# Pooling and state-space block followed by top-16 expert retrieval and normalization

A Trainium2 kernel in raw Bass, and a series of changes to it. Each change is traced through the code, then its result is given.

The kernel takes 1024 tokens in four superchunks of 256. The sync queue streams weight blocks through a ring of four buffers. The tensor engine multiplies them into PSUM banks, the scalar engine evacuates banks and applies activations, and the vector engine does the scan, top-k and normalization arithmetic. In the steady loop the front of superchunk c + 1 is woven with the expert stage of superchunk c, whose rows the GpSimd queue gathers into eight row buffers. Counting semaphores order the engines; several begin with a head start that stands for buffers free at the outset, and `dve.drain()` orders dependent vector instructions.

## The inputs

The reference program's inputs, by name, type and shape:

~~~text
x: float32 [1, 1024, 1024]
w_in: float32 [1, 1024, 9248]
pool_w: float32 [1, 4, 256, 256]
pool_scale: float32 [1, 1024]
conv_w: float32 [1, 4, 4096]
conv_b: float32 [1, 4096]
dt_bias: float32 [1, 32]
a_log: float32 [1, 32]
d_skip: float32 [1, 32]
ssm_norm_w: float32 [1, 2048]
ssm_out: float32 [1, 2048, 1024]
w_out: float32 [1, 1024, 1024]
ln1_g: float32 [1, 1024]
ln1_b: float32 [1, 1024]
w_q: float32 [1, 1024, 2048]
sub_keys: float32 [1, 2, 128, 128]
expert_u: float32 [1, 16384, 1024]
expert_v: float32 [1, 16384, 1024]
ln2_g: float32 [1, 1024]
ln2_b: float32 [1, 1024]
~~~

## The kernel

This version passes the check below. Parts that the changes do not touch are left out, as marked.

~~~python
from contextlib import ExitStack
import concourse.bass as bass
from concourse import mybir
ALU = mybir.AluOpType
ACT = mybir.ActivationFunctionType
AX = mybir.AxisListType
F32 = mybir.dt.float32
U32 = mybir.dt.uint32
ds = bass.ds
P = 128
SEQ = 1024
D = 1024
KD = D // P
T = 256
NT = T // P
NC = SEQ // T
WINDOWS = (2, 4, 8, 16)
HALO = 16
INNER = 2 * D
HEADS = 32
HD = 64
GROUPS = 8
HG = HEADS // GROUPS
GW = HG * HD
TAPS = 4
PH = 8
KEYS = 128
TOPK = 16
UNITS = NT * PH
NCAND = sum(TOPK // (i + 1) for i in range(TOPK))
ALPHA = 2.0 ** 0.25
EPS = 1e-5
NEG = -1e30
LOWEST = -3.4028234663852886e38
RING = 4
AJ = 4
BA, BC, BW, BD = 8 * AJ, 12, 4, 8
BLOCKS = BA + BC + BW + BD
MA, MC, MW, MD = 8, 8, 4, 8
MAINS = AJ * MA + MC + MW + MD
TA, TW, TD = 6, 4, 8
TURNS = AJ * TA + TW + TD
ROWS = 8
def build(nc, x, xt, wblocks, wdt, poolw, pscale, convw, convb, dtb, alog, dskip, normw,
          ln1g, ln1b, ln2g, ln2b, subkt, eu, ev, out):
    with ExitStack() as ctx:
        def sb(name, shape, dt=F32):
            return ctx.enter_context(nc.sbuf_tensor(name, shape, dt))
        def pb(name):
            return ctx.enter_context(nc.psum_tensor(name, [P, 512], F32))
        def sem(name):
            return ctx.enter_context(nc.semaphore(name))
# ... lines 53 to 63 left out
        lng1, lnb1 = sb("lng1", [P, D]), sb("lnb1", [P, D])
        lng2, lnb2 = sb("lng2", [P, D]), sb("lnb2", [P, D])
        cw = sb("cw", [P, AJ * 4 * 2, TAPS])
        cbias = sb("cbias", [P, AJ * 4 * 2])
# ... lines 68 to 82 left out
        BT, CT = sb("BT", [P, 2, T]), sb("CT", [P, 2, T])
# ... lines 84 to 100 left out
        NTH = NT * HEADS
# ... lines 102 to 151 left out
        turn_free = sem("turn_free")
        conv_raw, conv_out, conv_act = sem("conv_raw"), sem("conv_out"), sem("conv_act")
        pool_raw, pool_done = sem("pool_raw"), sem("pool_done")
        dt_proj, dt_abs, dt_exp, dt_u, dt_ln = (sem(n) for n in ("dt_proj", "dt_abs", "dt_exp", "dt_u", "dt_ln"))
        adt_ready, acum_ready, dec_in, dec_ready = (sem(n) for n in ("adt_ready", "acum_ready", "dec_in", "dec_ready"))
        adtc_ready = sem("adtc_ready")
        l_ready, lexp_ready = sem("l_ready"), sem("lexp_ready")
        cb_ready, m_done = sem("cb_ready"), sem("m_done")
        y_ready, y_free, st_ready, st_used = sem("y_ready"), sem("y_free"), sem("st_ready"), sem("st_used")
        rms_in, rms_sqrt, rms_rstd = sem("rms_in"), sem("rms_sqrt"), sem("rms_rstd")
        yn_ready = sem("yn_ready")
        pair_merged = sem("pair_merged")
        ln1_var, ln1_std, h_ready = sem("ln1_var"), sem("ln1_std"), sem("h_ready")
        topk_done = sem("topk_done")
        sm_in, sm_exp = sem("sm_in"), sem("sm_exp")
        idx_ready = sem("idx_ready")
        row_ready = [sem(f"row_ready{r}") for r in range(ROWS)]
        row_free = sem("row_free")
        gelu_ready = sem("gelu_ready")
        ln2_var, ln2_std, out_ready, out_done = (sem(n) for n in ("ln2_var", "ln2_std", "out_ready", "out_done"))
        BANKS = 2
        CONV = 2
        TURNED = 3
        LEXP = STATE = 1
        NCONST = 12
        def spread(ap, n):
            s = list(ap.shape)
            return ap.unsqueeze(len(s)).to_broadcast(s + [n])
        def heads(table, t, j, gg):
            return table[:, ds(t * HEADS + j * 2 * HG + gg * HG, HG)]
        def weave(slots, front, per_slot=1):
            for _ in slots:
                for _ in range(per_slot):
                    next(front, None)
            for _ in front:
                pass
        def emptied(eng, c, m):
            eng.wait_ge(main_free, c * MAINS + m + BANKS)
        def unturned(eng, c, m):
            eng.wait_ge(turn_free, c * TURNS + m + BANKS)
        block = ctx.enter_context(nc.Block())
        @block.sync
        def _(sp):
            for dst_, src in ((wdt_s[:, :, :], wdt), (subk[:, :, :], subkt), (cw[:, :, :], convw),
                              (cbias[:, :], convb), (psc[:, :], pscale), (nw[:, :], normw),
                              (dtb_s[:, :], dtb.to_broadcast([P, HEADS])),
                              (a_s[:, :], alog.to_broadcast([P, HEADS])),
                              (dsk[:, :], dskip.to_broadcast([P, HEADS])),
                              (lng1[:, :], ln1g.to_broadcast([P, D])), (lnb1[:, :], ln1b.to_broadcast([P, D])),
                              (lng2[:, :], ln2g.to_broadcast([P, D]))):
                sp.dma_start(dst_, src).then_inc(const_dma, 16)
            def load_blocks(c, b):
                for r in range(RING):
                    sp.wait_ge(block_done, c * BLOCKS + b + r + 1)
                    sp.dma_start(ring[r][:, :, :], wblocks[ds(b + r, 1), :, :].rearrange("o p (k n) -> (o p) k n", k=KD)
                                 ).then_inc(w_ready[r], 16)
            def load_xt(c):
                sp.dma_start(xT[:, :, :], xt[:, :, ds(c * T, T)]).then_inc(xt_ready, 16)
            def superchunk(c):
                with sp.Fori(0, AJ) as j:
                    load_blocks(c, j * 8)
                    sp.wait_ge(turn_ready, c * TURNS + (j - 1) * TA + 4 + TURNED)
                    sp.dma_start(pw[:, :, :], poolw[ds(j, 1), :, :, :].rearrange("o p k n -> (o p) k n")
                                 ).then_inc(pw_ready, 16)
                    load_blocks(c, j * 8 + 4)
                with sp.Fori(0, 2) as m:
                    load_blocks(c, BA + m * 4)
                sp.wait_ge(turn_ready, c * TURNS + AJ * TA + TURNED)
                sp.dma_start(xres, x[ds(c * T, T), :].rearrange("(t p) d -> p t d", p=P)).then_inc(xres_ready, 16)
                with sp.Fori(0, 4) as m:
                    load_blocks(c, BA + 8 + m * 4)
            load_xt(0)
            with sp.Fori(0, NC - 1) as c:
                superchunk(c)
                load_xt(c + 1)
            superchunk(NC - 1)
        @block.gpsimd
        def _(pool):
            pool.memset(ones[:, :], 1.0).then_inc(const_made, 1)
            pool.memset(mask[:, :, :], 0.0).then_inc(const_made, 1)
            pool.wait_ge(const_dma, 16 * NCONST)
            pool.memset(ident[:, :], 0.0).then_inc(const_made, 1)
            pool.wait_ge(const_made, 3)
            pool.affine_select(out=ident[:, :], in_=ident[:, :], compare_op=ALU.not_equal, fill=1.0, base=0,
                               pattern=[[1, P]], channel_multiplier=-1).then_inc(const_made, 1)
            pool.affine_select(out=upper[:, :], in_=ones[:, :], compare_op=ALU.is_ge, fill=0.0, base=0,
                               pattern=[[1, P]], channel_multiplier=-1).then_inc(const_made, 1)
            pool.affine_select(out=mask[:, :, :], in_=mask[:, :, :], compare_op=ALU.is_ge, fill=NEG, base=0,
                               pattern=[[0, HG], [1, P]], channel_multiplier=-1).then_inc(const_made, 1)
            pool.iota(iota[:, :], pattern=[[1, NCAND]], base=0, channel_multiplier=0,
                      allow_small_or_imprecise_dtypes=True).then_inc(const_made, 1)
            for w in range(4):
                pool.iota(pfix[:, w, :], pattern=[[1, 16]], base=1, channel_multiplier=0,
                          allow_small_or_imprecise_dtypes=True).then_inc(const_made, 1)
            count = pool.alloc_register("gathers_issued")
            pool.reg_mov(count, 1)
            with pool.Fori(0, NC * UNITS // 2) as pair:
                for b in range(2):
                    for table in (eu, ev):
                        for k in range(TOPK):
                            n = pool.snap(count)
                            if table is eu and k == 0:
                                pool.wait_ge(idx_ready, pair * 2 + b + 1)
                            pool.wait_ge(row_free, n)
                            pool.reg_add(count, count, 1)
                            pool.indirect_dma_start(rows[k % ROWS][:, :], None, table,
                                                    bass.IndirectOffsetOnAxis(ap=icur[b][:, k:k + 1], axis=0)
                                                    ).then_inc(row_ready[k % ROWS], 16)
        @block.tensor
        def _(pe):
            def block_in(c, turns, n):
                pe.wait_ge(w_ready[n % RING], (c * (BLOCKS // RING) + turns + n // RING + 1) * 16)
                return ring[n % RING]
            def bank(c, m, n):
                pe.wait_ge(main_free, c * MAINS + m + n + 1)
                return main[n % 2]
            def turn_bank(c, m, n):
                pe.wait_ge(turn_free, c * TURNS + m + n + 1)
                return turn[n % 2]
            def channels(dst_, w, src):
                for ct in range(2):
                    for k in range(KD):
                        last = pe.matmul(dst_[:, ct * T:(ct + 1) * T], w[:, k, ct * P:(ct + 1) * P], src[:, k, :],
                                         start=(k == 0), stop=(k == KD - 1))
                return last
            def tokens(dst_, w, src):
                for t in range(NT):
                    for k in range(KD):
                        last = pe.matmul(dst_[:, t * 256:(t + 1) * 256], src[:, k, t * P:(t + 1) * P], w[:, k, :],
                                         start=(k == 0), stop=(k == KD - 1))
                return last
            def dt_stage(c):
                pe.wait_ge(st_used, c * 4 * AJ + STATE)
                for t in range(NT):
                    for k in range(KD):
                        last = pe.matmul(stbank[:, 256 + t * HEADS:256 + (t + 1) * HEADS], xT[:, k, t * P:(t + 1) * P],
                                         wdt_s[:, k, :], start=(k == 0), stop=(k == KD - 1))
                last.then_inc(dt_proj, 1)
                pe.wait_ge(adt_ready, c + 1)
                pe.matmul(stbank[:, 320:320 + NTH], upper[:, :], adt[:, :], start=True, stop=True)
                pe.matmul(stbank[:, 384:384 + NTH], ones[:, :], adt[:, :], start=True, stop=True).then_inc(acum_ready, 1)
            def scan_scores(c, j, s):
                t, gg = s // 2, s % 2
                n = c * 4 * AJ + j * 4 + s
                pe.wait_ge(m_done, n + 2)
                pe.matmul(cbbank[:, 0:P], BT[:, gg, t * P:(t + 1) * P], CT[:, gg, t * P:(t + 1) * P],
                          start=True, stop=True).then_inc(cb_ready, 1)
                pe.wait_ge(lexp_ready, n + LEXP)
                pe.matmul(lbank[:, :], ident[:, :], mask[:, :, :].rearrange("p h l -> p (h l)"), start=True, stop=False,
                          skip_group_check=True)
                for h in range(HG):
                    last = pe.matmul(lbank[:, h * P:(h + 1) * P],
                                     adtc[:, t, gg * HG + h:gg * HG + h + 1].to_broadcast([P, P]), upper[:, :],
                                     start=False, stop=(h == HG - 1), skip_group_check=True)
                last.then_inc(l_ready, 1)
            def scan_outputs(c, j, s):
                t, gg = s // 2, s % 2
                n = c * 4 * AJ + j * 4 + s
                pe.wait_ge(m_done, n + 3)
                pe.wait_ge(y_free, n + 1)
                if s >= 2:
                    pe.wait_ge(st_used, n - 1 + STATE)
                pe.matmul(ybank[:, GW:2 * GW], CT[:, gg, t * P:(t + 1) * P],
                          state[:, ds(j * 2 * GW + gg * GW, GW)], start=True, stop=True)
                for h in range(HG):
                    last = pe.matmul(ybank[:, h * HD:(h + 1) * HD], mm[:, s % 2, h, :],
                                     xd[:, s % 2, h * HD:(h + 1) * HD], start=True, stop=True)
                last.then_inc(y_ready, 1)
                pe.wait_ge(st_used, n + STATE)
                pe.matmul(stbank[:, 0:GW], btok[:, t, gg * P:(gg + 1) * P], xdd[:, s % 2, :],
                          start=True, stop=True).then_inc(st_ready, 1)
            def front(c):
                pe.wait_ge(xt_ready, (c + 1) * 16)
                dt_stage(c)
                with pe.Fori(0, AJ) as j:
                    for n in range(8):
                        w = block_in(c, j * (8 // RING), n)
                        dst_ = bank(c, j * MA, n)
                        last = (tokens if n in (4, 5) else channels)(dst_, w, xT)
                        last.then_inc(block_done, 1)
                    conv0 = c * 4 * AJ + j * 4 + CONV
                    pe.wait_ge(conv_act, conv0 + 2)
                    for t in range(NT):
                        dst_ = turn_bank(c, j * TA, t)
                        for ct in range(4):
                            last = pe.transpose(dst_[:, ct * P:(ct + 1) * P], xs[:, ct, t * P:(t + 1) * P], ident[:, :])
                        last.then_inc(turn_ready, 1)
                    pe.wait_ge(conv_act, conv0 + 4)
                    dst_ = turn_bank(c, j * TA, 2)
                    for t in range(NT):
                        for ct in range(2):
# ... lines 343 to 393 left out
                with pe.Fori(0, 2) as i:
                    def query(hh):
                        w = block_in(c, (BA + BC + BW) // RING + i, hh)
                        dst_ = bank(c, AJ * MA + MC + MW + i * 4, hh)
                        channels(dst_, w, hT).then_inc(block_done, 1)
# ... lines 399 to 409 left out
                    for hh in range(4):
                        if hh < 3:
                            query(hh + 1)
                        score(hh)
            pe.sem_inc(block_done, RING)
            pe.sem_inc(turn_ready, TURNED)
            pe.wait_ge(const_dma, 16 * NCONST)
            pe.wait_ge(const_made, 11)
            pe.wait_ge(dve_ready, 1)
            with pe.Fori(0, NC) as c:
                front(c)
        @block.scalar
        def _(act):
            def filled(c, blocks, m):
                act.wait_ge(block_done, c * BLOCKS + blocks + RING)
                return main[m % 2]
            def turned(c, m, n):
                act.wait_ge(turn_ready, c * TURNS + m + n + 1 + TURNED)
                return turn[n % 2]
            def silu_conv(c, j, n):
                act.wait_ge(conv_out, c * 4 * AJ + j * 4 + n + 1 + CONV)
                dst_ = (xs[:, 0:2, :], xs[:, 2:4, :], BT[:, :, :], CT[:, :, :])[n]
                act.activation(dst_, cout[:, n % 2, :, :], ACT.Silu).then_inc(conv_act, 1)
# ... lines 433 to 440 left out
            def front_dt(c):
                act.wait_ge(dt_abs, c + 1)
                act.activation(dte[:, :], dte[:, :], ACT.Exp).then_inc(dt_exp, 1)
                act.wait_ge(dt_u, c + 1)
                act.activation(dtl[:, :], dtu[:, :], ACT.Ln).then_inc(dt_ln, 1)
                act.wait_ge(dec_in, c + 1)
                act.activation(dst[:, :], dst[:, :], ACT.Exp)
                act.activation(eacum[:, :], stbank[:, 320:320 + NTH], ACT.Exp)
                act.activation(cdec[:, :], stbank[:, 384:384 + NTH], ACT.Exp).then_inc(dec_ready, 1)
            def front_a1(c, j):
                raw_conv(c, j, 0)
                raw_conv(c, j, 1)
                silu_conv(c, j, 0)
                raw_conv(c, j, 2)
                silu_conv(c, j, 1)
                raw_conv(c, j, 3)
# ... lines 457 to 481 left out
            def decays(c, j, s):
                n = c * 4 * AJ + j * 4 + s
                act.wait_ge(l_ready, n + 1)
                act.wait_ge(m_done, n + 1)
                t, gg = s // 2, s % 2
                for h in range(HG):
                    last = act.activation(lexp[:, s % 2, h, :], lbank[:, h * P:(h + 1) * P], ACT.Exp,
                                          bias=nacum[:, ds(t * HEADS + j * 2 * HG + gg * HG + h, 1)])
                last.then_inc(lexp_ready, 1)
            def front_a4(c, j):
                for s in range(4):
# ... lines 493 to 507 left out
            def front_pair(c, q):
                if q >= 2:
                    act.wait_ge(pair_merged, c * 4 + q - 1)
                flat = lexp[:, q % 2, :, :].rearrange("p a b -> p (a b)")
                act.activation(flat, filled(c, BA + 3 * q + 1, 0)[:, :], ACT.Sigmoid).then_inc(main_free, 1)
                flat = mm[:, q % 2, :, :].rearrange("p a b -> p (a b)")
                act.copy(flat, filled(c, BA + 3 * q + 3, 1)[:, :]).then_inc(main_free, 1)
# ... lines 515 to 523 left out
            def front_d(c, i, half):
                def query(hh):
                    src = filled(c, BA + BC + BW + i * 4 + hh + 1, hh)[:, :].rearrange("p (a t) -> p a t", a=2)
                    act.copy(qT[:, hh % 2, :, :], src).then_inc(main_free, 1)
                def score(hh):
                    src = turned(c, AJ * TA + TW + i * 4, hh)[:, :].rearrange("p (a n) -> p a n", a=4)
                    act.wait_ge(topk_done, c * PH + i * 4 + hh + 1)
                    act.copy(ssb[:, hh % 2, :, :], src).then_inc(turn_free, 1)
                if half == 0:
                    query(0)
                    query(1)
                    score(0)
                    query(2)
                    score(1)
                elif half == 1:
                    query(3)
                    score(2)
                    score(3)
                elif half == 3:
                    act.wait_ge(sm_in, c * 2 + i + 1)
                    act.activation(bex, bex, ACT.Exp).then_inc(sm_exp, 1)
            def gelu(c, u, b):
                act.wait_ge(row_free, (c * UNITS + u) * 2 * TOPK + TOPK + ROWS)
                act.activation(hgel[:, b, :], hdot[:, b, :], ACT.Gelu).then_inc(gelu_ready, 1)
            def finish_tile(c, t):
                act.wait_ge(ln2_var, c * NT + t + 1)
                act.activation(pstd[:, :], pstd[:, :], ACT.Sqrt).then_inc(ln2_std, 1)
                act.wait_ge(out_ready, c * NT + t + 1)
                act.dma_start(out[ds(c * T + t * P, P), :], acc[:, :]).then_inc(out_done, 16)
            def superchunk(cf, cp):
                if cf is not None:
                    front_dt(cf)
                with act.Fori(0, AJ) as j:
                    if cf is not None:
                        front_a1(cf, j)
                    if cp is not None:
                        gelu(cp, j * 2, 0)
                    if cf is not None:
                        front_a2(cf, j)
                        front_a3(cf, j)
                    if cp is not None:
                        gelu(cp, j * 2 + 1, 1)
                    if cf is not None:
                        front_a4(cf, j)
                if cp is not None:
                    finish_tile(cp, 0)
                for i in range(2):
                    if cf is not None:
                        front_pair(cf, 2 * i)
                    if cp is not None:
                        gelu(cp, 8 + i, i)
                    if cf is not None:
                        front_pair(cf, 2 * i + 1)
                if cf is not None:
                    front_w(cf)
                if cp is not None:
                    gelu(cp, 10, 0)
                    gelu(cp, 11, 1)
                with act.Fori(0, 2) as i:
                    for b in range(2):
                        if cf is not None:
                            front_d(cf, i, 2 * b)
                        if cp is not None:
                            gelu(cp, 12 + i * 2 + b, b)
                        if cf is not None:
                            front_d(cf, i, 2 * b + 1)
                if cp is not None:
                    finish_tile(cp, 1)
            act.dma_start(lnb2[:, :], ln2b.to_broadcast([P, D])).then_inc(out_done, 16)
            act.sem_inc(main_free, BANKS)
            act.sem_inc(turn_free, BANKS)
            act.sem_inc(lexp_ready, LEXP)
            act.sem_inc(conv_act, CONV)
            act.wait_ge(const_dma, 16 * NCONST)
            act.activation(a_s[:, :], a_s[:, :], ACT.Exp).then_inc(a_made, 1)
            act.wait_ge(dve_ready, 1)
            superchunk(0, None)
            with act.Fori(0, NC - 1) as c:
                superchunk(c + 1, c)
            superchunk(None, NC - 1)
            act.wait_ge(out_done, 16 * (NC * NT + 1))
        @block.vector
        def _(dve):
            def front_dt(c):
                dve.wait_ge(dt_proj, c + 1)
                dve.tensor_tensor(dtv[:, :].rearrange("p (t h) -> p t h", t=NT),
                                  stbank[:, 256:256 + NTH].rearrange("p (t h) -> p t h", t=NT),
                                  dtb_s[:, :].unsqueeze(1).to_broadcast([P, NT, HEADS]), ALU.add)
                dve.drain()
                dve.tensor_scalar(dtu[:, :], dtv[:, :], -1.0, None, ALU.mult)
                dve.drain()
                dve.tensor_tensor(dte[:, :], dtv[:, :], dtu[:, :], ALU.min).then_inc(dt_abs, 1)
                dve.wait_ge(dt_exp, c + 1)
                dve.tensor_scalar(dtu[:, :], dte[:, :], 1.0, None, ALU.add).then_inc(dt_u, 1)
                dve.drain()
                dve.tensor_scalar(dt_[:, :], dtu[:, :], -1.0, None, ALU.add)
                dve.reciprocal(adt[:, :], dtu[:, :])
                dve.drain()
                dve.tensor_tensor(dte[:, :], dte[:, :], dt_[:, :], ALU.subtract)
                dve.drain()
                dve.tensor_tensor(dte[:, :], dte[:, :], adt[:, :], ALU.mult)
                dve.drain()
                dve.wait_ge(dt_ln, c + 1)
                dve.tensor_tensor(dtl[:, :], dtl[:, :], dte[:, :], ALU.add)
                dve.drain()
                dve.scalar_tensor_tensor(out=dt_[:, :], in0=dtv[:, :], scalar=0.0, in1=dtl[:, :],
                                         op0=ALU.max, op1=ALU.add)
                dve.drain()
                dve.tensor_tensor(adt[:, :].rearrange("p (t h) -> p t h", t=NT),
                                  dt_[:, :].rearrange("p (t h) -> p t h", t=NT),
                                  a_s[:, :].unsqueeze(1).to_broadcast([P, NT, HEADS]), ALU.mult).then_inc(adt_ready, 1)
                dve.wait_ge(acum_ready, c + 1)
                dve.tensor_scalar(nacum[:, :], stbank[:, 320:320 + NTH], -1.0, None, ALU.mult)
                dve.drain()
                dve.tensor_tensor(dst[:, :], stbank[:, 384:384 + NTH], nacum[:, :], ALU.add).then_inc(dec_in, 1)
                dve.wait_ge(dec_ready, c + 1)
                dve.tensor_tensor(dst[:, :], dst[:, :], dt_[:, :], ALU.mult)
                dve.drain()
# ... lines 642 to 659 left out
            def pooling(c, j, first):
                dve.wait_ge(pool_raw, c * AJ + j + 1)
                E = HALO + T
                src, dst_, reach = praw, psa, 1
                for w in range(4):
# ... lines 665 to 668 left out
                    if first:
                        fixed = yt1[:, 0:32].rearrange("p (a t) -> p a t", a=2)
                        dve.tensor_tensor(fixed, dst_[:, :, HALO:HALO + 16],
                                          pfix[:, w, :].unsqueeze(1).to_broadcast([P, 2, 16]), ALU.mult)
                        dve.drain()
                        spans = ((fixed, slice(0, 16)), (dst_[:, :, HALO + 16:E], slice(16, T)))
# ... lines 675 to 683 left out
                        else:
                            last = dve.scalar_tensor_tensor(out=o, in0=s, scalar=coef, in1=o,
                                                            op0=ALU.mult, op1=ALU.add)
                    if w == 3:
                        last.then_inc(pool_done, 1)
                    dve.drain()
                    src, dst_, reach = dst_, (psb if dst_ is psa else psa), 2 * reach
                    yield
            def merge_pool(c, j):
                unturned(dve, c, j * TA + 4)
                dve.tensor_tensor(merged[:, ds(j * 2, 2), :], asb, gps, ALU.mult)
                yield
            def scan_pre(c, j, s):
                t, gg = s // 2, s % 2
                n = c * 4 * AJ + j * 4 + s
                xv = xtok[:, t, gg * GW:(gg + 1) * GW].rearrange("p (h d) -> p h d", h=HG)
                dve.tensor_tensor(xd[:, s % 2, :].rearrange("p (h d) -> p h d", h=HG), xv,
                                  spread(heads(dt_, t, j, gg), HD), ALU.mult)
                dve.tensor_tensor(xdd[:, s % 2, :].rearrange("p (h d) -> p h d", h=HG), xv,
                                  spread(heads(dst, t, j, gg), HD), ALU.mult)
                yield
                dve.wait_ge(cb_ready, n + 1)
                dve.wait_ge(lexp_ready, n + 1 + LEXP)
                dve.tensor_tensor(mm[:, s % 2, :, :], lexp[:, s % 2, :, :],
                                  cbbank[:, 0:P].unsqueeze(1).to_broadcast([P, HG, P]), ALU.mult).then_inc(m_done, 1)
                yield
            def scan_post(c, j, s):
                t, gg = s // 2, s % 2
                n = c * 4 * AJ + j * 4 + s
                xv = xtok[:, t, gg * GW:(gg + 1) * GW].rearrange("p (h d) -> p h d", h=HG)
                y3 = yt1[:, :].rearrange("p (h d) -> p h d", h=HG)
                dve.drain()
                dve.tensor_tensor(yt2[:, :].rearrange("p (h d) -> p h d", h=HG), xv,
                                  spread(dsk[:, ds(j * 2 * HG + gg * HG, HG)], HD), ALU.mult)
                st = state[:, ds(j * 2 * GW + gg * GW, GW)]
                dve.wait_ge(y_ready, n + 1)
                dve.tensor_tensor(y3, ybank[:, GW:2 * GW].rearrange("p (h d) -> p h d", h=HG),
                                  spread(heads(eacum, t, j, gg), HD), ALU.mult)
                dve.tensor_tensor(st.rearrange("p (h d) -> p h d", h=HG), st.rearrange("p (h d) -> p h d", h=HG),
                                  spread(heads(cdec, t, j, gg), HD), ALU.mult)
                dve.drain()
                dve.tensor_tensor(yt1[:, :], yt1[:, :], ybank[:, 0:GW], ALU.add).then_inc(y_free, 1)
                dve.wait_ge(st_ready, n + 1)
                dve.tensor_tensor(st, st, stbank[:, 0:GW], ALU.add).then_inc(st_used, 1)
                yield
                dve.drain()
# ... lines 730 to 736 left out
            def rms_scale(c, j):
                dve.drain()
                dve.tensor_scalar(rms[:, :], rms[:, :], 1.0 / GW, EPS, ALU.mult, ALU.add).then_inc(rms_in, 1)
                yield
                dve.wait_ge(rms_sqrt, c * AJ + j + 1)
                dve.reciprocal(rmsr[:, :], rms[:, :]).then_inc(rms_rstd, 1)
                yield
            def front_a1(c, j):
                yield from conv(c, j, 0)
                yield from conv(c, j, 1)
            def front_a2(c, j, first):
                yield from conv(c, j, 2)
                yield from conv(c, j, 3)
                yield from pooling(c, j, first)
# ... lines 751 to 820 left out
            def candidates():
# ... lines 822 to 826 left out
                for src, dst_ in ((tm, cand), (tf, candi)):
                    at = 0
                    for a in range(5):
                        n = TOPK // (a + 1)
                        dve.tensor_tensor(dst_[:, :, at:at + n], src[:, :, 1, 0:n],
                                          src[:, :, 0, a:a + 1].to_broadcast([P, 8, n]), ALU.add)
                        at += n
                    for a in range(5, 8):
                        dve.tensor_tensor(dst_[:, :, at:at + 2], src[:, :, 1, 0:2],
                                          src[:, :, 0, a:a + 1].to_broadcast([P, 8, 2]), ALU.add)
                        at += 2
                    dve.tensor_tensor(dst_[:, :, at:at + 8], src[:, :, 0, 8:16],
                                      src[:, :, 1, 0:1].to_broadcast([P, 8, 8]), ALU.add)
                    yield
                dve.drain()
# ... lines 842 to 845 left out
                    dve.max_index(pos[:, u, 0:8], bm[:, u, 0:8], s)
                    dve.match_replace(cnext, bm[:, u, 0:8], s, LOWEST)
                    dve.drain()
                    dve.max(bm[:, u, 8:16], cnext)
                    dve.drain()
                    dve.max_index(pos[:, u, 8:16], bm[:, u, 8:16], cnext)
                    if u % 2:
                        yield
                dve.drain()
                dve.tensor_copy(posf, pos[:, :, :])
                dve.tensor_tensor(bex, bm, bm[:, :, 0:1].to_broadcast([P, 8, TOPK]), ALU.subtract).then_inc(sm_in, 1)
                dve.drain()
                yield
            def choose(c, i):
                for u in range(8):
                    dve.tensor_tensor(sel1, iota[:, :].unsqueeze(1).to_broadcast([P, TOPK, NCAND]),
                                      spread(posf[:, u, :], NCAND), ALU.is_equal)
                    dve.drain()
                    dve.tensor_tensor(sel1, sel1, candi[:, u, :].unsqueeze(1).to_broadcast([P, TOPK, NCAND]), ALU.mult)
                    dve.drain()
                    yield
                    dve.tensor_reduce(self_[:, u, :], sel1, AX.X, ALU.add)
                    dve.drain()
                    yield
                dve.wait_ge(sm_exp, c * 2 + i + 1)
                dve.tensor_reduce(bsum, bex, AX.X, ALU.add)
                dve.drain()
                dve.reciprocal(bsum, bsum)
                dve.drain()
                for t in range(NT):
                    to = ds(t * PH + i * 4, 4)
                    dve.tensor_copy(idxf[:, to, :], self_[:, t:8:2, :])
                    dve.tensor_tensor(gatef[:, to, :], bex[:, t:8:2, :],
                                      spread(bsum.rearrange("p (h t) -> p h t", t=NT)[:, :, t], TOPK), ALU.mult)
                dve.drain()
                yield
            def front_d(c, i, quarter):
                if quarter < 2:
                    yield from side_topk(c, i, 2 * quarter)
                    yield from side_topk(c, i, 2 * quarter + 1)
                elif quarter == 2:
                    yield from candidates()
                else:
                    yield from choose(c, i)
            def take_over():
                dve.tensor_copy(idxp[:, 0:UNITS, :], idxf[:, :, :])
                dve.tensor_copy(gatep[:, :, :], gatef[:, :, :])
                dve.tensor_copy(hp[:, :, :], hf[:, :, :])
                dve.drain()
            def next_indices(u, b):
                dve.tensor_copy(icur[b][:, :].unsqueeze(1), idxp[:, ds(u, 1), :]).then_inc(idx_ready, 1)
            def dots(c, t, u, b):
                for k in range(TOPK):
                    dve.wait_ge(row_ready[k % ROWS], (c * UNITS * 4 + u * 4 + k // ROWS + 1) * 16)
                    r = rows[k % ROWS][:, :]
                    last = dve.tensor_tensor_reduce(r, r, hp[:, t, :], 1.0, 0.0, ALU.mult, ALU.add, hdot[:, b, k:k + 1])
                    last.then_inc(row_free, 1)
                    yield
            def sums(c, u, b):
                dve.wait_ge(gelu_ready, c * UNITS + u + 1)
                dve.tensor_tensor(hact[:, b:b + 1, :], hgel[:, b:b + 1, :], gatep[:, ds(u, 1), :], ALU.mult)
                for k in range(TOPK):
                    dve.drain()
                    dve.wait_ge(row_ready[k % ROWS], (c * UNITS * 4 + u * 4 + 2 + k // ROWS + 1) * 16)
                    dve.scalar_tensor_tensor(out=acc[:, :], in0=rows[k % ROWS][:, :], scalar=hact[:, b, k:k + 1],
                                             in1=acc[:, :], op0=ALU.mult, op1=ALU.add).then_inc(row_free, 1)
                    yield
            def start_tile(c, t):
                dve.wait_ge(out_done, (c * NT + t + 1) * 16)
                dve.tensor_scalar(acc[:, :], hp[:, t, :], ALPHA, None, ALU.mult)
            def finish_tile(c, t):
                dve.drain()
                for a in range(2):
                    dve.bn_stats(pstats[:, a, :], acc[:, a * 512:(a + 1) * 512])
                dve.drain()
                dve.bn_aggr(pmv[:, :], pstats[:, :, :])
                dve.drain()
                dve.tensor_scalar(pstd[:, :], pmv[:, 1:2], EPS, None, ALU.add).then_inc(ln2_var, 1)
                dve.wait_ge(ln2_std, c * NT + t + 1)
                dve.reciprocal(prst[:, :], pstd[:, :])
                dve.drain()
                dve.tensor_scalar(acc[:, :], acc[:, :], pmv[:, 0:1], prst[:, :], ALU.subtract, ALU.mult)
                dve.drain()
                dve.tensor_tensor(acc[:, :], acc[:, :], lng2[:, :], ALU.mult)
                dve.drain()
                dve.tensor_tensor(acc[:, :], acc[:, :], lnb2[:, :], ALU.add).then_inc(out_ready, 1)
            def none():
                return iter(())
            def superchunk(cf, cp, first=False):
                f, e = cf is not None, cp is not None
                if e:
                    take_over()
                if f:
                    front_dt(cf)
                if e:
                    start_tile(cp, 0)
                with dve.Fori(0, AJ) as j:
                    for b in range(2):
                        a, z = ((front_a1(cf, j), front_a2(cf, j, first)) if b == 0
                                else (front_a3(cf, j), front_a4(cf, j))) if f else (none(), none())
                        if e:
                            next_indices(j * 2 + b + 1, 1 - b)
                        weave(dots(cp, 0, j * 2 + b, b) if e else none(), a)
                        weave(sums(cp, j * 2 + b, b) if e else none(), z, 2 if b else 1)
                if e:
                    finish_tile(cp, 0)
                for i in range(2):
                    if e:
                        next_indices(9 + i, 1 - i)
                    weave(dots(cp, 1, 8 + i, i) if e else none(), front_pair(cf, 2 * i) if f else none())
                    if e and i == 0:
                        start_tile(cp, 1)
                    weave(sums(cp, 8 + i, i) if e else none(), front_pair(cf, 2 * i + 1) if f else none())
                if e:
                    next_indices(11, 1)
                weave(dots(cp, 1, 10, 0) if e else none(), front_w(cf) if f else none())
                if e:
                    weave(sums(cp, 10, 0), none())
                    next_indices(12, 0)
                    weave(dots(cp, 1, 11, 1), none())
                    weave(sums(cp, 11, 1), none())
                with dve.Fori(0, 2) as i:
                    if e:
                        dve.tensor_copy(idxp[:, UNITS, :], idxf[:, 0, :])
                        dve.drain()
                    for b in range(2):
                        if e:
                            next_indices(13 + i * 2 + b, 1 - b)
                        weave(dots(cp, 1, 12 + i * 2 + b, b) if e else none(), front_d(cf, i, 2 * b) if f else none())
                        weave(sums(cp, 12 + i * 2 + b, b) if e else none(), front_d(cf, i, 2 * b + 1) if f else none())
                if e:
                    finish_tile(cp, 1)
            dve.sem_inc(conv_out, CONV)
            dve.sem_inc(m_done, 2)
            dve.sem_inc(y_free, 1)
            dve.sem_inc(st_used, STATE)
            dve.sem_inc(topk_done, 2)
            dve.sem_inc(row_free, ROWS)
            dve.memset(pcoef[:, :, :], 0.0)
            dve.memset(ctail[:, :, :], 0.0)
            dve.memset(ptail[:, :, :], 0.0)
            dve.memset(state[:, :], 0.0)
            dve.drain()
            for w in range(4):
                dve.memset(pcoef[:, w, w:w + 1], 1.0 / WINDOWS[w])
            dve.wait_ge(const_made, 11)
            for w in range(4):
                dve.tensor_scalar(pfix[:, w, :], pfix[:, w, :], float(WINDOWS[w]), None, ALU.min)
            dve.drain()
            dve.reciprocal(pfix[:, :, :], pfix[:, :, :])
            dve.drain()
            for w in range(4):
                dve.tensor_scalar(pfix[:, w, :], pfix[:, w, :], float(WINDOWS[w]), None, ALU.mult)
            dve.wait_ge(const_dma, 16 * NCONST)
            dve.wait_ge(a_made, 1)
            dve.tensor_scalar(a_s[:, :], a_s[:, :], -1.0, None, ALU.mult).then_inc(dve_ready, 1)
            dve.drain()
            superchunk(0, None, first=True)
            dve.tensor_copy(icur[0][:, :], idxf[:, 0, :]).then_inc(idx_ready, 1)
            with dve.Fori(0, NC - 1) as c:
                superchunk(c + 1, c)
            superchunk(None, NC - 1)
_OUT = (1, SEQ, D)
def kernel(**inputs):
# ... lines 1010 to 1016 left out
    def blk(w, col):
        return w[:, col:col + 256].reshape(KD, P, 256).transpose(1, 0, 2).reshape(P, KD * 256)
# ... lines 1019 to 1028 left out
    def by_block(v):
        v = v.reshape(-1, 4096)
        cols = []
        for j in range(AJ):
            for c0 in (512 * j, 512 * j + 256, INNER + 256 * j, INNER + D + 256 * j):
                cols += [v[:, c0:c0 + P], v[:, c0 + P:c0 + 2 * P]]
        return np.stack(cols, 0).transpose(2, 0, 1)
    x = a["x"][0]
    arrays = {
# ... lines 1038 to 1046 left out
        "normw": a["ssm_norm_w"][0].reshape(INNER // P, P).T,
        "ln1g": a["ln1_g"], "ln1b": a["ln1_b"], "ln2g": a["ln2_g"], "ln2b": a["ln2_b"],
        "subkt": a["sub_keys"][0].transpose(2, 0, 1),
        "eu": a["expert_u"][0], "ev": a["expert_v"][0],
# ... lines 1051 to 1053 left out
    args = [nc.dram_tensor(k, v.shape, mybir.dt.from_np(v.dtype), kind="ExternalInput").ap() for k, v in arrays.items()]
    args.append(nc.dram_tensor("h_out", (SEQ, D), F32, kind="ExternalOutput").ap())
# ... lines 1056 to 1059 left out
~~~

## The check

Each version is built for the chip and then run in the instruction-level simulator with its race detector on. The run must end, and the outputs must be finite and agree with the reference within bounds. A version can fail by a data race (a PSUM bank conflict among them), a semaphore race, a deadlock, NaN or inf, wrong values, a read of memory that it has not written, or a refusal by the build. The simulator fills memory that was never written with NaN and refuses most reads of bytes that still belong to an earlier tile.

## Change 1, to the kernel above

~~~diff
--- before.py
+++ after.py
@@ -171,9 +171,8 @@
         ln2_var, ln2_std, out_ready, out_done = (sem(n) for n in ("ln2_var", "ln2_std", "out_ready", "out_done"))
         BANKS = 2
         CONV = 2
-        TURNED = 3
-        LEXP = STATE = 1
-        NCONST = 12
+        TURNED = 2
+        NCONST = 13
         def spread(ap, n):
             s = list(ap.shape)
             return ap.unsqueeze(len(s)).to_broadcast(s + [n])
@@ -198,7 +197,7 @@
                               (a_s[:, :], alog.to_broadcast([P, HEADS])),
                               (dsk[:, :], dskip.to_broadcast([P, HEADS])),
                               (lng1[:, :], ln1g.to_broadcast([P, D])), (lnb1[:, :], ln1b.to_broadcast([P, D])),
-                              (lng2[:, :], ln2g.to_broadcast([P, D]))):
+                              (lng2[:, :], ln2g.to_broadcast([P, D])), (lnb2[:, :], ln2b.to_broadcast([P, D]))):
                 sp.dma_start(dst_, src).then_inc(const_dma, 16)
             def load_blocks(c, b):
                 for r in range(RING):
@@ -281,7 +280,7 @@
                                          start=(k == 0), stop=(k == KD - 1))
                 return last
             def dt_stage(c):
-                pe.wait_ge(st_used, c * 4 * AJ + STATE)
+                pe.wait_ge(st_used, c * 4 * AJ)
                 for t in range(NT):
                     for k in range(KD):
                         last = pe.matmul(stbank[:, 256 + t * HEADS:256 + (t + 1) * HEADS], xT[:, k, t * P:(t + 1) * P],
@@ -296,7 +295,7 @@
                 pe.wait_ge(m_done, n + 2)
                 pe.matmul(cbbank[:, 0:P], BT[:, gg, t * P:(t + 1) * P], CT[:, gg, t * P:(t + 1) * P],
                           start=True, stop=True).then_inc(cb_ready, 1)
-                pe.wait_ge(lexp_ready, n + LEXP)
+                pe.wait_ge(lexp_ready, n)
                 pe.matmul(lbank[:, :], ident[:, :], mask[:, :, :].rearrange("p h l -> p (h l)"), start=True, stop=False,
                           skip_group_check=True)
                 for h in range(HG):
@@ -310,14 +309,14 @@
                 pe.wait_ge(m_done, n + 3)
                 pe.wait_ge(y_free, n + 1)
                 if s >= 2:
-                    pe.wait_ge(st_used, n - 1 + STATE)
+                    pe.wait_ge(st_used, n - 1)
                 pe.matmul(ybank[:, GW:2 * GW], CT[:, gg, t * P:(t + 1) * P],
                           state[:, ds(j * 2 * GW + gg * GW, GW)], start=True, stop=True)
                 for h in range(HG):
                     last = pe.matmul(ybank[:, h * HD:(h + 1) * HD], mm[:, s % 2, h, :],
                                      xd[:, s % 2, h * HD:(h + 1) * HD], start=True, stop=True)
                 last.then_inc(y_ready, 1)
-                pe.wait_ge(st_used, n + STATE)
+                pe.wait_ge(st_used, n)
                 pe.matmul(stbank[:, 0:GW], btok[:, t, gg * P:(gg + 1) * P], xdd[:, s % 2, :],
                           start=True, stop=True).then_inc(st_ready, 1)
             def front(c):
@@ -589,10 +588,8 @@
                             front_d(cf, i, 2 * b + 1)
                 if cp is not None:
                     finish_tile(cp, 1)
-            act.dma_start(lnb2[:, :], ln2b.to_broadcast([P, D])).then_inc(out_done, 16)
             act.sem_inc(main_free, BANKS)
             act.sem_inc(turn_free, BANKS)
-            act.sem_inc(lexp_ready, LEXP)
             act.sem_inc(conv_act, CONV)
             act.wait_ge(const_dma, 16 * NCONST)
             act.activation(a_s[:, :], a_s[:, :], ACT.Exp).then_inc(a_made, 1)
@@ -601,9 +598,10 @@
             with act.Fori(0, NC - 1) as c:
                 superchunk(c + 1, c)
             superchunk(None, NC - 1)
-            act.wait_ge(out_done, 16 * (NC * NT + 1))
+            act.wait_ge(out_done, 16 * NC * NT)
         @block.vector
         def _(dve):
+            scored = dve.alloc_register("heads_scored")
             def front_dt(c):
                 dve.wait_ge(dt_proj, c + 1)
                 dve.tensor_tensor(dtv[:, :].rearrange("p (t h) -> p t h", t=NT),
@@ -703,7 +701,7 @@
                                   spread(heads(dst, t, j, gg), HD), ALU.mult)
                 yield
                 dve.wait_ge(cb_ready, n + 1)
-                dve.wait_ge(lexp_ready, n + 1 + LEXP)
+                dve.wait_ge(lexp_ready, n + 1)
                 dve.tensor_tensor(mm[:, s % 2, :, :], lexp[:, s % 2, :, :],
                                   cbbank[:, 0:P].unsqueeze(1).to_broadcast([P, HG, P]), ALU.mult).then_inc(m_done, 1)
                 yield
@@ -911,7 +909,7 @@
                                              in1=acc[:, :], op0=ALU.mult, op1=ALU.add).then_inc(row_free, 1)
                     yield
             def start_tile(c, t):
-                dve.wait_ge(out_done, (c * NT + t + 1) * 16)
+                dve.wait_ge(out_done, (c * NT + t) * 16)
                 dve.tensor_scalar(acc[:, :], hp[:, t, :], ALPHA, None, ALU.mult)
             def finish_tile(c, t):
                 dve.drain()
@@ -978,7 +976,6 @@
             dve.sem_inc(conv_out, CONV)
             dve.sem_inc(m_done, 2)
             dve.sem_inc(y_free, 1)
-            dve.sem_inc(st_used, STATE)
             dve.sem_inc(topk_done, 2)
             dve.sem_inc(row_free, ROWS)
             dve.memset(pcoef[:, :, :], 0.0)
~~~

The change moves the lnb2 load to the sync queue's constant DMAs, with NCONST and TURNED adjusted, drops the LEXP, STATE and out_done head starts with matching wait edits, and allocates a register. Two things are to be checked: whether each wait on lexp_ready, st_used and out_done still demands the same completed step, and whether const_dma and turn_ready thresholds match their new counts.

`act.sem_inc(lexp_ready, LEXP)` and `dve.sem_inc(st_used, STATE)` each gave a head start of 1, and the waits lose that same 1. `pe.wait_ge(lexp_ready, n)` asks for n runs of `decays`, and `dve.wait_ge(lexp_ready, n + 1)` for n + 1. `st_used` at `n`, `n - 1` and `c * 4 * AJ` asks for n, n - 1 and 16c runs of `scan_post`. On `out_done` the 16 of the lnb2 load is gone, so `(c * NT + t) * 16` means c * NT + t stores of `acc`, and 16 * 8 = 128 is all of them. Every wait demands the runs or stores it demanded before; the lnb2 load is now left to `const_dma`.

The sync list now holds 13 loads of 16 each. `16 * NCONST` is 208, the full sum, so the wait passes only when all have landed. The vector engine takes that wait before its first superchunk, ahead of the `lnb2` read in `finish_tile`.

`TURNED` stands in `pe.sem_inc(turn_ready, TURNED)` and in each printed `turn_ready` wait, so both sides move together. The smallest threshold, at c = 0 and j = 0, is -6 + 4 + 2 = 0. No printed line uses `scored`.

Verdict: it passes the check.

Result: the version passed the check.

## Change 2, on top of change 1

~~~diff
--- before.py
+++ after.py
@@ -601,7 +601,6 @@
             act.wait_ge(out_done, 16 * NC * NT)
         @block.vector
         def _(dve):
-            scored = dve.alloc_register("heads_scored")
             def front_dt(c):
                 dve.wait_ge(dt_proj, c + 1)
                 dve.tensor_tensor(dtv[:, :].rearrange("p (t h) -> p t h", t=NT),
@@ -863,7 +862,6 @@
                     dve.drain()
                     yield
                     dve.tensor_reduce(self_[:, u, :], sel1, AX.X, ALU.add)
-                    dve.drain()
                     yield
                 dve.wait_ge(sm_exp, c * 2 + i + 1)
                 dve.tensor_reduce(bsum, bex, AX.X, ALU.add)
~~~

The change removes the unused register scored and the drain that follows the tensor_reduce into self_ inside choose's loop. Two things are to be checked: whether the next pass of the loop writes sel1 only after the tensor_reduce has read it, and whether every self_ column has landed before the tensor_copy into idxf reads it.

For each of eight values of u, `choose` writes `sel1` with `ALU.is_equal`, drains, writes it with `ALU.mult`, drains, and reduces it into `self_[:, u, :]`. Between that reduction and the `is_equal` of the next u there is now only a `yield`. When `weave` pairs `choose` with `sums`, each step of `sums` holds a `dve.drain()`. In `superchunk(0, None, first=True)`, however, `e` is false, the slots are `none()`, and `for _ in front:` issues the passes back to back.

The Trainium skill's page "VectorE: DVE Perf Modes" lets a Vector instruction that is not held start before earlier ones have finished. These operands all span the 128 partitions, so no change of quadrant holds it. The write of `sel1` for u = 1 is therefore not ordered behind the reduction's read for u = 0.

For `self_`, the eight reductions write separate columns. Before `dve.tensor_copy(idxf[:, to, :], ...)` come the `bsum` reduction, a drain, the reciprocal and a second drain, so every column has landed. That place holds; the race is on `sel1`.

Verdict: it fails with a data race.

Result: the version failed with a data race.

~~~text
RaceCondition: Single-core race (core 0)
WRITE(late) without proper synchronization with prior op READ(late) which is DVE instruction #609, but this WRITE is only synchronized with DVE instructions through #608.
Prior Instruction I-3956 : DVE TensorReduce out=[dt.float32@late_set+3232:[[4096, 128], [1, 16]]] in=[dt.float32@late_set+2048:[[4096, 128], [50, 16], [1, 50]]] op=AluOpType.add axis=AxisListType.X 
Current Instruction I-3957 : DVE TensorTensor out=[dt.float32@late_set+2048:[[4096, 128], [1, 800]]] in=[dt.float32@iota_set:[[50, 128], [0, 16], [1, 50]], dt.float32@late_set+3120:[[4096, 128], [1, 16], [0, 50]]] op=AluOpType.is_equal 
~~~

## Change 3, to the kernel above

~~~diff
--- before.py
+++ after.py
@@ -296,7 +296,7 @@
                 pe.wait_ge(m_done, n + 2)
                 pe.matmul(cbbank[:, 0:P], BT[:, gg, t * P:(t + 1) * P], CT[:, gg, t * P:(t + 1) * P],
                           start=True, stop=True).then_inc(cb_ready, 1)
-                pe.wait_ge(lexp_ready, n + LEXP)
+                pe.wait_ge(lexp_ready, n)
                 pe.matmul(lbank[:, :], ident[:, :], mask[:, :, :].rearrange("p h l -> p (h l)"), start=True, stop=False,
                           skip_group_check=True)
                 for h in range(HG):
~~~

The change lowers the tensor engine's wait on lexp_ready in scan_scores from n + LEXP to n. Two things are to be checked: whether decays has finished reading lbank for step n - 1 before the mask matmul overwrites it, and whether the m_done wait at n + 2, through scan_pre's own waits, establishes the order that this matmul needs.

`decays` of step n - 1 reads `lbank` in four activations, and the last of them raises `lexp_ready`. That semaphore has a head start of 1, so `pe.wait_ge(lexp_ready, n)` now asks for n - 1 runs, steps 0 to n - 2. This wait alone does not cover the read of step n - 1.

Earlier in `scan_scores` stands `pe.wait_ge(m_done, n + 2)`. `m_done` begins at 2, so n products must be complete, that of step n - 1 included. In `scan_pre` the product of step n - 1 sits behind `dve.wait_ge(lexp_ready, n + 1 + LEXP)` taken at n - 1. The threshold there is n + 1, which is the head start and n runs of `decays`, step n - 1 included.

The chain is closed: the fourth activation of step n - 1, `lexp_ready`, the product, `m_done`, then the mask matmul of step n. The scalar queue is strict FIFO, so the first three activations lie before the fourth. At n = 0 there is no earlier step. The write of `lbank` stays behind its reads.

Verdict: it passes the check.

Result: the version passed the check.

## Change 4, to the kernel above

~~~diff
--- before.py
+++ after.py
@@ -317,7 +317,7 @@
                     last = pe.matmul(ybank[:, h * HD:(h + 1) * HD], mm[:, s % 2, h, :],
                                      xd[:, s % 2, h * HD:(h + 1) * HD], start=True, stop=True)
                 last.then_inc(y_ready, 1)
-                pe.wait_ge(st_used, n + STATE)
+                pe.wait_ge(st_used, n)
                 pe.matmul(stbank[:, 0:GW], btok[:, t, gg * P:(gg + 1) * P], xdd[:, s % 2, :],
                           start=True, stop=True).then_inc(st_ready, 1)
             def front(c):
~~~

The change lowers the last wait on st_used in scan_outputs from n + STATE to n. Two things are to be checked: whether scan_post of step n - 1 has finished reading stbank[:, 0:GW] before the matmul of step n writes it, and whether the m_done and y_free waits earlier in scan_outputs order that read before the write.

`scan_post` reads `stbank[:, 0:GW]` in the add that raises `st_used`, and `dve.sem_inc(st_used, STATE)` gives that semaphore a head start of 1. The threshold n therefore asks for n - 1 runs of `scan_post`. At n = 1 it is 1, met by the head start with no run finished, while the add of step 0 may still be reading the bank.

`y_free` at n + 1 = 2, less its head start of 1, counts one `yt1` add. That add stands just before `dve.wait_ge(st_ready, n + 1)` and the `stbank` read, so it leaves the read open. `m_done` at n + 3 counts step n's product in `scan_pre`. `mm`, `xd` and `xdd` have two slots by `s % 2`, where one would do if `scan_pre` of step n came after `scan_post` of step n - 1 had waited for `y_ready` and `st_ready`; so step n is prepared first, and this count does not cover the read either.

The tensor engine's write and the vector engine's read thus meet unordered in one 2 KiB bank. The Trainium skill's page "PSUM — Partial Sum Buffer" makes that a collision.

Verdict: it fails with a data race.

Result: the version failed with a data race.

~~~text
PsumBankConflict: PSUM bank conflict (core 0): PE WRITE(stbank) and the earlier DVE READ(stbank) both use PSUM bank 7, partitions 0-31, and nothing orders them: the earlier instruction is DVE instruction #94 and engine PE is only synchronized with DVE instructions through #93. Two engines may not access one 2048-byte PSUM bank within the same 32-partition quadrant at the same time, reads included and whether or not their bytes overlap (here partitions 0-127 on DVE and 0-127 on PE): the bank is one single-ported RAM per partition and the hardware does not arbitrate. On trn2 the NEFF runs to completion and NRT reports TRAINIUM_NC_ERROR_TYPE_PSUM_COLLISION (NRT_EXEC_COMPLETED_WITH_ERR, code 1004), a colliding read can return corrupted data and a colliding Activation or DVE write is mostly dropped; measured for every pairing of a PE write, an Activation read or write and a DVE read or write in one block, clean across quadrants and across banks. Order the two with a semaphore wait, or put them on different banks. (neuron-cc's scheduler fences such pairs, in a pass concourse does not run; Tile serializes the accesses to each PSUM bank.)
[cut]
~~~

## Change 5, to the kernel above

~~~diff
--- before.py
+++ after.py
@@ -601,7 +601,7 @@
             with act.Fori(0, NC - 1) as c:
                 superchunk(c + 1, c)
             superchunk(None, NC - 1)
-            act.wait_ge(out_done, 16 * (NC * NT + 1))
+            act.wait_ge(out_done, 16 * NC * NT)
         @block.vector
         def _(dve):
             def front_dt(c):
~~~

The change lowers the scalar engine's final wait on out_done from 16 * (NC * NT + 1) to 16 * NC * NT. Two things are to be checked: whether the threshold covers every DMA that increments out_done, the lnb2 load included, and whether the last store from acc to out has landed before the program ends.

Two kinds of DMA raise `out_done`. The lnb2 load at the head of the scalar program adds 16, and `finish_tile` stores `acc` once per tile, 4 * 2 = 8 times, adding 128. The total is 144. The final wait is now `16 * NC * NT`, which is 128, so one DMA's worth of increments is left uncovered.

Before the last tile, the vector engine's `start_tile` with c = 3 and t = 1 waits for `(c * NT + t + 1) * 16` = 128, which is the lnb2 load and seven stores. Only after that does it compute the tile and raise `out_ready`, and only after `out_ready` does the scalar engine issue the eighth store. When that store is issued, `out_done` already stands at 128.

The final wait therefore passes at once, with the eighth store still in flight. The vector engine's largest wait on `out_done` is the same 128. Nothing in these programs waits for the rise to 144, so the program ends without being ordered behind the last store into `out`.

Verdict: it fails with a semaphore race.

Result: the version failed with a semaphore race.

~~~text
SemaphoreRace: The program ends on core 0 but no engine of the core is ordered after these semaphore increments. Wait for each on core 0 before the program ends (a plain Pool drain also waits for Pool's own DMAs):
  semaphore $163 out_done: Activation (I-3092) (incremented it to 144)
~~~

## Change 6, on top of change 1

This one passes the check and is taken as given; later changes start from it.

~~~diff
--- before.py
+++ after.py
@@ -601,7 +601,6 @@
             act.wait_ge(out_done, 16 * NC * NT)
         @block.vector
         def _(dve):
-            scored = dve.alloc_register("heads_scored")
             def front_dt(c):
                 dve.wait_ge(dt_proj, c + 1)
                 dve.tensor_tensor(dtv[:, :].rearrange("p (t h) -> p t h", t=NT),
~~~

## Change 7, on top of change 6

~~~diff
--- before.py
+++ after.py
@@ -171,8 +171,9 @@
         ln2_var, ln2_std, out_ready, out_done = (sem(n) for n in ("ln2_var", "ln2_std", "out_ready", "out_done"))
         BANKS = 2
         CONV = 2
-        TURNED = 2
-        NCONST = 13
+        TURNED = 3
+        LEXP = STATE = 1
+        NCONST = 12
         def spread(ap, n):
             s = list(ap.shape)
             return ap.unsqueeze(len(s)).to_broadcast(s + [n])
~~~

The change sets TURNED to 3 and NCONST to 12 and defines LEXP and STATE as 1, leaving the DMA list and the waits as they are. Two things are to be checked: whether turn_ready's initial increment and all its waits shift by the same amount, and whether const_dma at 16 * NCONST means that every load in the sync queue's list has landed.

`pe.sem_inc(turn_ready, TURNED)` sets the initial count, and the printed waits, two in `superchunk` of the sync program and one in `turned`, add the same `TURNED`. Raising it from 2 to 3 moves both sides by 1. At c = 0 and j = 0 the threshold is -6 + 4 + 3 = 1 against an initial 3, so it passes as it must. `LEXP` and `STATE` are only names here: the printed waits on `lexp_ready` and `st_used` use neither, and no head start is issued for either semaphore.

The sync list still holds 13 loads, from `wdt_s` to `lnb2`, all counted on `const_dma`: 13 * 16 = 208. `16 * NCONST` is now 192. The loads are issued with no wait between them, and each spreads over DMA engines that finish independently, so increments of the thirteenth load can make up for those an earlier load still owes.

The scalar engine's `act.wait_ge(const_dma, 16 * NCONST)` can thus pass with any one load unfinished. The next line takes `ACT.Exp` of `a_s`, the eighth load, which may not have landed. The count does not determine which loads are complete.

Verdict: it fails with a semaphore race.

Result: the version failed with a semaphore race.

~~~text
SemaphoreRace: Activation (I-1917) waits for semaphore $100 const_dma >= 192, which can be met by SP (I-52) (incremented it to 16), SP (I-53) (incremented it to 32), SP (I-54) (incremented it to 48), SP (I-55) (incremented it to 64), SP (I-56) (incremented it to 80), SP (I-57) (incremented it to 96), SP (I-58) (incremented it to 112), SP (I-59) (incremented it to 128), SP (I-60) (incremented it to 144), SP (I-61) (incremented it to 160), SP (I-62) (incremented it to 176), SP (I-63) (incremented it to 192) and also by SP (I-53) (incremented it to 32), SP (I-54) (incremented it to 48), SP (I-55) (incremented it to 64), SP (I-56) (incremented it to 80), SP (I-57) (incremented it to 96), SP (I-58) (incremented it to 112), SP (I-59) (incremented it to 128), SP (I-60) (incremented it to 144), SP (I-61) (incremented it to 160), SP (I-62) (incremented it to 176), SP (I-63) (incremented it to 192), SP (I-64) (incremented it to 208): on hardware the wait may pass after either.
~~~
